# Loading and semaphore bookkeeping for the expert weight slabs of the first two expert slots

A Trainium2 kernel in raw Bass, reviewed for correctness before it was run.

## The reference

~~~python
import math
import jax, jax.numpy as jnp
from jax import lax
import numpy as np
D_MODEL = 1024
BATCH = 1
SEQ = 256
DEPTH = 2
MEM_LEN = 256
EPS = 1e-6
SB_HEADS = 8
SB_HEAD_DIM = 64
SB_WIDTH = SB_HEADS * SB_HEAD_DIM
SB_BLOCK = 128
GLA_HEADS = 4
GLA_DK = 64
GLA_DV = 128
GLA_KW = GLA_HEADS * GLA_DK
GLA_VW = GLA_HEADS * GLA_DV
GLA_GATE_RANK = 16
GLA_GATE_TAU = 16.0
GLA_CHUNK = 64
CA_HEADS = 4
CA_HEAD_DIM = 128
CA_WIDTH = CA_HEADS * CA_HEAD_DIM
N_BRANCH = 3
IN_SPLITS = (SB_WIDTH, SB_WIDTH, SB_WIDTH, GLA_KW, GLA_KW, GLA_VW, GLA_GATE_RANK, GLA_VW, CA_WIDTH, N_BRANCH * D_MODEL)
IN_WIDTH = 3 * SB_WIDTH + 2 * GLA_KW + 2 * GLA_VW + GLA_GATE_RANK + CA_WIDTH + N_BRANCH * D_MODEL
D_FF = 2816
N_EXPERTS = 8
TOP_K = 2
D_FF_EXPERT = 3584
N_DENSE = (DEPTH + 1) // 2
N_MOE = DEPTH // 2
kernel_name = 'hybrid_sb_gla_memxattn_moe_trunk'
def rms_norm(x, g):
    xf = x.astype(jnp.float32)
    y = xf * lax.rsqrt(jnp.mean(xf * xf, axis=-1, keepdims=True) + EPS)
    return (y * g.astype(jnp.float32)).astype(x.dtype)
def split_heads(t, n):
    b, s, w = t.shape
    return t.reshape(b, s, n, w // n).transpose(0, 2, 1, 3)
def merge_heads(t):
    b, h, s, d = t.shape
    return t.transpose(0, 2, 1, 3).reshape(b, s, h * d)
def stick_breaking_attention(q, k, v):
    s_len, d = q.shape[2], q.shape[3]
    scale = d ** -0.5
    outs = []
    for i in range(s_len // SB_BLOCK):
        q0 = i * SB_BLOCK
        q1 = q0 + SB_BLOCK
        qb = q[:, :, q0:q1].astype(jnp.float32)
        kb = k[:, :, :q1].astype(jnp.float32)
        z = jnp.einsum('bhtd,bhsd->bhts', qb, kb) * scale
        causal = jnp.arange(q1)[None, :] < jnp.arange(q0, q1)[:, None]
        log_beta = jax.nn.log_sigmoid(z)
        log_1m_beta = jnp.where(causal, log_beta - z, 0.0)
        tail = lax.cumsum(log_1m_beta, axis=3, reverse=True) - log_1m_beta
        w = jnp.where(causal, jnp.exp(log_beta + tail), 0.0)
        outs.append(jnp.einsum('bhts,bhsd->bhtd', w.astype(v.dtype), v[:, :, :q1]))
    return jnp.concatenate(outs, axis=2)
def gla_chunked(q, k, v, log_a):
    b_, h_, s_len, dk = q.shape
    dv = v.shape[-1]
    c = GLA_CHUNK
    n = s_len // c
    qf = q.astype(jnp.float32).reshape(b_, h_, n, c, dk) * (dk ** -0.5)
    kf = k.astype(jnp.float32).reshape(b_, h_, n, c, dk)
    vf = v.astype(jnp.float32).reshape(b_, h_, n, c, dv)
    cum = jnp.cumsum(log_a.astype(jnp.float32).reshape(b_, h_, n, c, dk), axis=3)
    cum_last = cum[:, :, :, -1:, :]
    q_dec = qf * jnp.exp(cum)
    k_inv = kf * jnp.exp(-cum)
    k_end = kf * jnp.exp(cum_last - cum)
    tri = jnp.tril(jnp.ones((c, c), dtype=bool))
    scores = jnp.where(tri, jnp.einsum('bhnid,bhnjd->bhnij', q_dec, k_inv), 0.0)
    o_intra = jnp.einsum('bhnij,bhnjv->bhniv', scores, vf)
    kv_chunk = jnp.einsum('bhnjd,bhnjv->bhndv', k_end, vf)
    decay_chunk = jnp.exp(cum_last[:, :, :, 0, :])
    def step(state, inp):
        dec, kv = inp
        return dec[..., None] * state + kv, state
    _, states = lax.scan(step, jnp.zeros((b_, h_, dk, dv), jnp.float32),
                         (jnp.moveaxis(decay_chunk, 2, 0), jnp.moveaxis(kv_chunk, 2, 0)))
    states = jnp.moveaxis(states, 0, 2)
    o_inter = jnp.einsum('bhnid,bhndv->bhniv', q_dec, states)
    return (o_intra + o_inter).reshape(b_, h_, s_len, dv).astype(v.dtype)
def memory_cross_attention(q, mk, mv):
    d = q.shape[-1]
    s = jnp.einsum('bhtd,bhmd->bhtm', q.astype(jnp.float32), mk.astype(jnp.float32)) * (d ** -0.5)
    p = jax.nn.softmax(s, axis=-1)
    return jnp.einsum('bhtm,bhmd->bhtd', p.astype(mv.dtype), mv)
def hybrid_mixer(x, mem, norm_g, w_in, sb_q_g, sb_k_g, gla_a_up, gla_a_b, gla_o_g, ca_q_g, ca_k_g,
                 mem_norm_g, w_mem_kv, w_br_sb, w_br_gla, w_br_ca, w_out):
    b_, s_len, dm = x.shape
    h = rms_norm(x, norm_g)
    proj = h @ w_in
    offsets = np.cumsum(IN_SPLITS)[:-1].tolist()
    sb_q, sb_k, sb_v, g_q, g_k, g_v, g_a, g_r, ca_q, gates = jnp.split(proj, offsets, axis=-1)
    q_a = rms_norm(split_heads(sb_q, SB_HEADS), sb_q_g)
    k_a = rms_norm(split_heads(sb_k, SB_HEADS), sb_k_g)
    o_a = merge_heads(stick_breaking_attention(q_a, k_a, split_heads(sb_v, SB_HEADS)))
    log_a = jax.nn.log_sigmoid((g_a @ gla_a_up + gla_a_b).astype(jnp.float32)) / GLA_GATE_TAU
    o_b = gla_chunked(split_heads(g_q, GLA_HEADS), split_heads(g_k, GLA_HEADS),
                      split_heads(g_v, GLA_HEADS), split_heads(log_a, GLA_HEADS))
    o_b = merge_heads(rms_norm(o_b, gla_o_g)) * jax.nn.silu(g_r)
    mkv = rms_norm(mem, mem_norm_g) @ w_mem_kv
    m_k, m_v = jnp.split(mkv, 2, axis=-1)
    q_c = rms_norm(split_heads(ca_q, CA_HEADS), ca_q_g)
    k_c = rms_norm(split_heads(m_k, CA_HEADS), ca_k_g)
    o_c = merge_heads(memory_cross_attention(q_c, k_c, split_heads(m_v, CA_HEADS)))
    g = jax.nn.sigmoid(gates.astype(jnp.float32)).astype(x.dtype).reshape(b_, s_len, N_BRANCH, dm)
    merged = g[:, :, 0] * (o_a @ w_br_sb) + g[:, :, 1] * (o_b @ w_br_gla) + g[:, :, 2] * (o_c @ w_br_ca)
    return merged @ w_out
def swiglu(h, w_gate_up, w_down):
    gt, up = jnp.split(h @ w_gate_up, 2, axis=-1)
    return (jax.nn.silu(gt) * up) @ w_down
def moe_swiglu(h, w_router, w_gate_up, w_down):
    b_, s_len, dm = h.shape
    t = h.reshape(-1, dm)
    logits = (t @ w_router).astype(jnp.float32)
    top_val, top_idx = lax.top_k(logits, TOP_K)
    top_w = jax.nn.softmax(top_val, axis=-1)
    combine = jnp.sum(jax.nn.one_hot(top_idx, N_EXPERTS, dtype=jnp.float32) * top_w[..., None], axis=1)
    combine = combine.astype(t.dtype)
    y = jnp.zeros_like(t)
    for e in range(N_EXPERTS):
        y = y + combine[:, e:e + 1] * swiglu(t, w_gate_up[e], w_down[e])
    return y.reshape(b_, s_len, dm)
def setup_inputs(seed: int = 0) -> dict:
    key = jax.random.key(seed)
    ks = jax.random.split(key, 24)
    f32 = jnp.float32
    L = DEPTH
    def nrm(k, shape, fan_in):
        return jax.random.normal(k, shape, f32) * (fan_in ** -0.5)
    def gain(k, shape):
        return 1.0 + 0.1 * jax.random.normal(k, shape, f32)
    return {
        'x': jax.random.normal(ks[0], (BATCH, SEQ, D_MODEL), f32),
        'mem': jax.random.normal(ks[1], (BATCH, MEM_LEN, D_MODEL), f32),
        'mix_norm_g': gain(ks[2], (L, D_MODEL)),
        'w_in': nrm(ks[3], (L, D_MODEL, IN_WIDTH), D_MODEL),
        'sb_q_g': gain(ks[4], (L, SB_HEAD_DIM)),
        'sb_k_g': gain(ks[5], (L, SB_HEAD_DIM)),
        'gla_a_up': nrm(ks[6], (L, GLA_GATE_RANK, GLA_KW), GLA_GATE_RANK),
        'gla_a_b': 0.1 * jax.random.normal(ks[7], (L, GLA_KW), f32),
        'gla_o_g': gain(ks[8], (L, GLA_DV)),
        'ca_q_g': gain(ks[9], (L, CA_HEAD_DIM)),
        'ca_k_g': gain(ks[10], (L, CA_HEAD_DIM)),
        'mem_norm_g': gain(ks[11], (L, D_MODEL)),
        'w_mem_kv': nrm(ks[12], (L, D_MODEL, 2 * CA_WIDTH), D_MODEL),
        'w_br_sb': nrm(ks[13], (L, SB_WIDTH, D_MODEL), SB_WIDTH),
        'w_br_gla': nrm(ks[14], (L, GLA_VW, D_MODEL), GLA_VW),
        'w_br_ca': nrm(ks[15], (L, CA_WIDTH, D_MODEL), CA_WIDTH),
        'w_out': nrm(ks[16], (L, D_MODEL, D_MODEL), D_MODEL),
        'ffn_norm_g': gain(ks[17], (L, D_MODEL)),
        'ff_w_gate_up': nrm(ks[18], (N_DENSE, D_MODEL, 2 * D_FF), D_MODEL),
        'ff_w_down': nrm(ks[19], (N_DENSE, D_FF, D_MODEL), D_FF),
        'moe_w_router': nrm(ks[20], (N_MOE, D_MODEL, N_EXPERTS), D_MODEL),
        'moe_w_gate_up': nrm(ks[21], (N_MOE, N_EXPERTS, D_MODEL, 2 * D_FF_EXPERT), D_MODEL),
        'moe_w_down': nrm(ks[22], (N_MOE, N_EXPERTS, D_FF_EXPERT, D_MODEL), D_FF_EXPERT),
    }
def reference(x, mem, mix_norm_g, w_in, sb_q_g, sb_k_g, gla_a_up, gla_a_b, gla_o_g, ca_q_g, ca_k_g,
              mem_norm_g, w_mem_kv, w_br_sb, w_br_gla, w_br_ca, w_out, ffn_norm_g,
              ff_w_gate_up, ff_w_down, moe_w_router, moe_w_gate_up, moe_w_down):
    for layer in range(DEPTH):
        x = x + hybrid_mixer(x, mem, mix_norm_g[layer], w_in[layer], sb_q_g[layer], sb_k_g[layer],
                             gla_a_up[layer], gla_a_b[layer], gla_o_g[layer], ca_q_g[layer], ca_k_g[layer],
                             mem_norm_g[layer], w_mem_kv[layer], w_br_sb[layer], w_br_gla[layer],
                             w_br_ca[layer], w_out[layer])
        h = rms_norm(x, ffn_norm_g[layer])
        j = layer // 2
        if layer % 2 == 0:
            x = x + swiglu(h, ff_w_gate_up[j], ff_w_down[j])
        else:
            x = x + moe_swiglu(h, moe_w_router[j], moe_w_gate_up[j], moe_w_down[j])
    return x
_drawn_inputs = setup_inputs
def setup_inputs(seed=0):
    import zlib
    import numpy as np
    out = dict(_drawn_inputs(seed))
    spreads = {}
    factors = {'ca_q_g': 2.844}
    for name, (base, spread) in spreads.items():
        noise = np.random.default_rng([zlib.crc32(name.encode()), seed]).standard_normal(out[name].shape)
        drawn = base * np.exp(spread * noise) if base else spread * noise
        out[name] = __import__('jax').numpy.asarray(drawn.astype(out[name].dtype))
    for name, factor in factors.items():
        out[name] = (out[name] * factor).astype(out[name].dtype)
    return out
~~~

## The kernel before

This version passed the check below.

Parts that the change does not touch are left out, as marked.

~~~python
from contextlib import ExitStack
import concourse.bass as bass
from concourse import mybir
F32 = mybir.dt.float32
F32R = mybir.dt.float32r
I32 = mybir.dt.int32
U32 = mybir.dt.uint32
ALU = mybir.AluOpType
ACT = mybir.ActivationFunctionType
AX = mybir.AxisListType
P = 128
SEQ, DM, MEM = 256, 1024, 256
NT = SEQ // P
KT = DM // P
LAYERS = 2
EPS = 1e-6
BW = 512
SB_HEADS, SB_DH = 8, 64
GLA_HEADS, GLA_DK, GLA_DV, GLA_CHUNK, GATE_RANK, GATE_TAU = 4, 64, 128, 64, 16, 16.0
CA_HEADS, CA_DH = 4, 128
BRANCHES = 3
D_FF, EXPERTS, D_EXP = 2816, 8, 3584
C_SBQ, C_SBK, C_SBV, C_GQK, C_GV = 0, BW, 2 * BW, 3 * BW, 4 * BW
C_GA = C_GV + GLA_HEADS * GLA_DV
C_GR = C_GA + GATE_RANK
C_CAQ = C_GR + GLA_HEADS * GLA_DV
C_GATE = C_CAQ + CA_HEADS * CA_DH
SLAB = 1024
RAW, SPLIT = 5, 5
AHEAD = SPLIT - 1
CA_DELAY = 4
GROUP = 4
EXP_SLAB = 2048
EXP_RAW, LOAD = 21, 3
SINGLE = 3 * EXP_RAW
FF_BLOCKS = [(c, min(BW, D_FF - c)) for c in range(0, D_FF, BW)]
FF_PARTS = [FF_BLOCKS[:3], FF_BLOCKS[3:]]
FF_KT = 3 * BW // P
STEP = [(c, min(DM, D_EXP - c)) for c in range(0, D_EXP, DM)]
STEPS = len(STEP)
GU = [KT * 2 * w // EXP_SLAB for _, w in STEP]
DN = [w // P * DM // EXP_SLAB for _, w in STEP]
EXP_SLABS = sum(GU) + sum(DN)
HT = DM // P
LANE, LANES = 32, 4
OUT = DM // LANES
HT_END = STEP[-1][1] // P
assert EXP_SLABS % EXP_RAW == 0 and EXP_RAW % LOAD == 0
def blocks_of(i):
    return BLOCKS_AT[i] if type(i) is int and i < len(BLOCKS_AT) else FEW_BLOCKS
def column(n):
    return slice(n, n + 1) if type(n) is int else bass.ds(n, 1)
def is_first(i):
    return type(i) is int and i == 0
WIDE_BLOCKS, FEW_BLOCKS = 3, 2
CAP, FEW = WIDE_BLOCKS * LANE, FEW_BLOCKS * LANE
BLOCKS_AT = (3, 2, 3, 2, 3, 3, 2)
FEW_SLOTS = EXPERTS - BLOCKS_AT.count(WIDE_BLOCKS)
RANK_OF_SLOT = (0, 1, 5, 2, 6, 7, 3, 4)
OVER = 6
SLOTS = EXPERTS + OVER
TURNS = 4
BIAS = 32
GAINS = 16 * LAYERS * 10
class Product:
    def __init__(self, name, layer, kind, lhs, slabs, width, banks, taker):
        self.name, self.layer, self.kind, self.lhs = name, layer, kind, lhs
        self.slabs, self.width, self.banks, self.taker = slabs, width, banks, taker
        n = len(slabs)
        if name.startswith("branch") or name == "out":
            sizes = [min(GROUP, n - i) for i in range(0, n, GROUP)]
        elif name == "ff_down":
            sizes = [GROUP] + [1] * (n - 2 * GROUP) + [GROUP]
        else:
            sizes = [1] * n
        self.set_groups(sizes, {i for i, k in enumerate(sizes) if k > 1})
    def set_groups(self, sizes, by_tile):
        self.groups = [range(sum(sizes[:i]), sum(sizes[:i + 1])) for i in range(len(sizes))]
        self.by_tile = by_tile
def product_table(w_in, w_mem_kv, w_br, w_out, ff_gu, ff_down):
    table = []
    def add(name, layer, kind, lhs, slabs, width, banks, taker):
        p = Product(name, layer, kind, lhs, slabs, width, banks, taker)
        p.first = sum(len(q.slabs) for q in table)
        p.end = p.first + len(slabs)
        p.before = [q for q in table if q.banks & banks][-3:]
        p.nth = sum(q.taker == taker for q in table) + 1
        table.append(p)
    pairs = [frozenset((0, 1)), frozenset((2, 3))]
    four = frozenset(range(4))
    turn = [0]
    def cols(name, layer, w, c, width, lhs, taker, pair=None):
        if pair is None:
            pair = turn[0] % 2
            turn[0] += 1
        v = w.rearrange("(k p) n -> p k n", p=P)[:, :, c:c + width]
        if width < 256:
            slabs = [v]
        else:
            n = SLAB // width
            slabs = [v[:, k:k + n, :] for k in range(0, KT, n)]
        add(name, layer, "cols", lhs, slabs, width, pairs[pair], taker)
    def rows(name, layer, w, r, n, lhs, banks):
        slabs = [w[r + P * k:r + P * (k + 1), :] for k in range(n)]
        add(name, layer, "rows", lhs, slabs, DM, banks, "rows")
    for l in range(LAYERS):
        cols("mem_k", l, w_mem_kv[l], 0, BW, "xt0", "act")
        for name, c in (("sb_q", C_SBQ), ("sb_k", C_SBK), ("sb_v", C_SBV)):
            cols(name, l, w_in[l], c, BW, "xt1", "act")
        cols("mem_v", l, w_mem_kv[l], BW, BW, "xt0", "act")
        for name, c, width in (("gla_qk", C_GQK, BW), ("ca_q", C_CAQ, BW), ("gla_v", C_GV, BW),
                               ("gla_a", C_GA, GATE_RANK), ("gla_r", C_GR, BW)):
            cols(name, l, w_in[l], c, width, "xt1", "act")
        for b in range(BRANCHES):
            for h in range(2):
                cols(f"gate{h}", l, w_in[l], C_GATE + b * DM + h * BW, BW, "xt1", "act")
            rows(f"branch{b}", l, w_br[b][l], 0, 4, f"ot{b % 2}", four)
        rows("out", l, w_out[l], 0, KT, "xt0", four)
        if l == 0:
            for part in FF_PARTS:
                for c, width in part:
                    cols("ff_gate", l, ff_gu, c, width, "xt0", "act", 0)
                    cols("ff_up", l, ff_gu, D_FF + c, width, "xt0", "dve", 1)
                rows("ff_down", l, ff_down, part[0][0], sum(x[1] for x in part) // P, "ht", four)
    [p for p in table if p.name == "ff_gate"][0].set_groups([GROUP], {0})
    return table
def trunk(nc, x_in, mem_in, mix_norm_g, w_in, sb_q_g, sb_k_g, gla_a_up, gla_a_b, gla_o_g, ca_q_g,
          ca_k_g, mem_norm_g, w_mem_kv, w_br_sb, w_br_gla, w_br_ca, w_out, ffn_norm_g, ff_gate_up,
          ff_down, moe_router, moe_slabs, out):
    table = product_table(w_in, w_mem_kv, (w_br_sb, w_br_gla, w_br_ca), w_out, ff_gate_up[0],
                          ff_down[0])
    flat = [s for p in table for s in p.slabs]
    PRE = len(flat)
    tokens = x_in[0].rearrange("(t p) d -> p t d", p=P)
    memory_in = mem_in[0].rearrange("(t p) d -> p t d", p=P)
    result = out[0].rearrange("(t p) d -> p t d", p=P)
    with ExitStack() as ctx:
        def sb(name, shape, dt=F32):
            return ctx.enter_context(nc.sbuf_tensor(name, shape, dt))
        def sem(name):
            return ctx.enter_context(nc.semaphore(name))
        xs = sb("xs", [P, NT, DM])
        head_gains = sb("head_gains", [P, LAYERS, 5])
        gaT = sb("gaT", [BIAS + 1, SEQ])
        ms = sb("ms", [P, 8])
        rstd = sb("rstd", [P, 8])
        hms, hrs = sb("hms", [P, 16]), sb("hrs", [P, 16])
        half = sb("half", [P, 16])
        nms, nrstd = sb("nms", [P, NT]), sb("nrstd", [P, NT])
        mem_rstd = sb("mem_rstd", [P, NT])
        ident = sb("ident", [P, P])
        neg_tri = sb("neg_tri", [P, P])
        neg_one = sb("neg_one", [P, P])
        cum_tri = sb("cum_tri", [P, P])
        rev_tri = sb("rev_tri", [P, P])
        token_no = sb("token_no", [P, NT, 2])
        slot_i = sb("slot_i", [1, 1 + EXPERTS + OVER], I32)
        topu = sb("topu", [P, NT, EXPERTS], U32)
        token_of = sb("token_of", [P, 1], I32)
        route_w = sb("route_w", [P, KT, EXPERTS])
        with ExitStack() as trunk_only:
            def early(name, shape, dt=F32):
                return trunk_only.enter_context(nc.sbuf_tensor(name, shape, dt))
            qT = early("qT", [P, 4, SEQ])
            kT = early("kT", [P, 4, SEQ])
            sv = early("sv", [P, NT, BW])
            gqk = early("gqk", [P, NT, BW])
            tok = early("tok", [P, NT, BW])
            sq = early("sq", [P, NT, BW])
# ... lines 170 to 184 left out
            a_up = early("a_up", [BIAS + 1, LAYERS, GLA_HEADS * GLA_DK])
        exp_raw = sb("exp_raw", [P, EXP_RAW, EXP_SLAB])
        with nc.sbuf_tensor("xg_tok", [P, DM], F32) as xg_tok:
            pass
# ... lines 189 to 194 left out
        small = sb("small", [P, 1536])
        exp_slots = [exp_raw[:, n, :] for n in range(EXP_RAW)]
        route_x = exp_raw[:, 19, :].rearrange("p (t k c) -> p t k c", t=NT, k=KT)
        xt1 = r1[:, 0:4096].rearrange("p (s k t) -> p s k t", s=2, k=KT)
# ... lines 199 to 230 left out
        E = EXPERTS
# ... lines 232 to 246 left out
        pa = ctx.enter_context(nc.psum_tensor("pa", [P, 4 * BW], F32))
        ps = ctx.enter_context(nc.psum_tensor("ps", [P, 4 * BW], F32))
# ... lines 249 to 287 left out
        stored, tail_scattered = sem("stored"), sem("tail_scattered")
        first_ready = [sem(f"first_ready{i}") for i in range(EXP_RAW)]
        more_ready = [sem(f"more_ready{i}") for i in range(EXP_RAW // LOAD)]
        end_ready = [sem(f"end_ready{i}") for i in range(LOAD)]
        END = EXP_SLABS - LOAD
        def load_ready(i, j):
            if j % EXP_RAW == END % EXP_RAW:
                return i * 16
            return i * (16 * EXP_SLABS // EXP_RAW) + 16 * (j // EXP_RAW)
        def wait_slab(pe, i, j):
            if type(i) is int and i * EXP_SLABS + j < SINGLE:
                pe.wait_ge(first_ready[j % EXP_RAW], 16 * ((i * EXP_SLABS + j) // EXP_RAW + 1))
            elif j >= END:
                pe.wait_ge(end_ready[j - END], i * 16 + 16)
            elif j % LOAD == 0:
                pe.wait_ge(more_ready[j % EXP_RAW // LOAD], load_ready(i, j))
        def lanes_wide(s):
            return STEP[s][1] // LANES
# ... lines 306 to 327 left out
        h_rows = nc.dram_tensor("h_rows", [SEQ, DM], F32)
# ... lines 329 to 369 left out
        NORMED = ("mem_k", "sb_q", "sb_k", "ca_q")
# ... lines 371 to 375 left out
                    side()
                    continue
                if g == 0:
                    edge("first")
                side()
                side()
                final = g == len(p.groups) - 1
                if p.kind == "rows" and final:
                    take(0)
                    edge("tile0")
                splits_until(s + 1)
                if final and first_out(p):
                    edge("tile1")
                    take(1)
                splits_until(s + 2)
                side()
                if final and not first_out(p):
                    edge("tile1")
                side()
                if p.kind == "rows" and final and not first_out(p):
                    take(1)
                splits_until(s + 3)
        def pause(n):
            for _ in range(n):
                yield
        def after_norm(p):
            return p is first_gate
        def last_out(p):
            return p.name == "out" and p.layer == LAYERS - 1
        def first_out(p):
            return p.name == "out" and p.layer == 0
        LEFT, RIGHT = slice(0, BW), slice(BW, DM)
        LEFT_K, RIGHT_K = slice(0, KT // 2), slice(KT // 2, KT)
        start_x = [a[:, :, :].rearrange("p t c -> p (t c)") for a in (tok, sq)]
        def turned_half(t, half):
            return ps[:, t * DM:(t + 1) * DM][:, half].rearrange("p (k t) -> p k t", t=P)
        def nth_of(name, l):
            return [p.nth for p in table if p.name == name and p.layer == l][0]
        def acts_before(p):
            return sum(q.taker == "act" for q in table[:table.index(p)])
        def residual(name, l, t):
            q = [q for q in table if q.name == name and q.layer == l][-1]
            return NT * (q.nth - 1) + t + 1
        def head_number(p):
            return [q for q in table if q.name in NORMED].index(p) + 1
        def head_dim(p):
            return SB_DH if p.name in ("sb_q", "sb_k") else CA_DH
        def hidden_before(p):
            return sum(len(FF_PARTS[i]) for i in range([q for q in table if q.name == "ff_down"]
                                                       .index(p)))
        def hidden_tile(p):
            c = [q for q in table if q.name == "ff_up"].index(p)
            part = [x for x in FF_PARTS if FF_BLOCKS[c] in x][0]
            return (FF_BLOCKS[c][0] - part[0][0]) // P
        @block.sync
        def _(sp):
            sp.dma_start(hn[:, 0, :], memory_in[:, 0, :]).then_inc(first_tile[0], 16)
            sp.dma_start(gain[:, :], mem_norm_g[0].rearrange("(o d) -> o d", o=1)
                         .broadcast_to([P, DM])).then_inc(first_gain, 16)
            sp.dma_start(hn[:, 1, :], memory_in[:, 1, :]).then_inc(first_tile[1], 16)
            EARLY = {20: 1, 16: 1, 15: 1, 13: 1, 12: 1, 10: 1, 4: 1, 3: 1, 2: 1, 1: 2}
            branch1 = [p for p in table if p.name == "branch1"][-1]
            last_gate = [p for p in table if p.name == "gate1"][-1]
            def first_slabs():
                for j in (0, 1, 2, 3, 4, 20, 5, 6, 7, 17, 18, 9, 10, 11, 12, 13, 14, 15, 8, 16, 19):
                    if j == 0:
                        sp.wait_ge(branch_lo, BRANCHES + 1)
                    elif j == 1:
                        sp.wait_ge(branch_lo, BRANCHES + 2)
                    elif j == 4:
                        sp.wait_ge(ca_max, LAYERS)
                    elif j == 20:
                        sp.wait_ge(slab_used, branch1.end)
                    elif j == 5:
                        sp.wait_ge(branch_lo, BRANCHES + 3)
                    elif j == 17:
                        sp.wait_ge(slab_used, last_gate.end)
                    elif j == 9:
                        sp.wait_ge(lo_ready, PRE)
                    elif j == 11:
                        sp.wait_ge(slab_used, PRE)
                    elif j == 8:
                        sp.wait_ge(norm_done, NT * 3 * LAYERS)
                    elif j == 19:
                        sp.wait_ge(route_logit, NT)
                    sp.dma_start(exp_slots[j], moe_slabs[0, j // LOAD, :, j % LOAD, :])\
                        .then_inc(first_ready[j], 16)
                    yield
            def single_slabs(e, i, js):
                for j in js:
                    sp.wait_ge(slab_used, i * EXP_SLABS + (PRE + j + 1 - EXP_RAW))
                    sp.dma_start(exp_slots[j % EXP_RAW], moe_slabs[bass.ds(e, 1), j // LOAD, :, j % LOAD, :]
                                 .rearrange("e p n -> (e p) n"))\
                        .then_inc(first_ready[j % EXP_RAW], 16)
            def expert_slabs(e, i, begin=0):
                for j in range(begin, END, LOAD):
                    sp.wait_ge(slab_used, i * EXP_SLABS + (PRE + j + LOAD - EXP_RAW))
                    n = j % EXP_RAW
                    sp.dma_start(exp_raw[:, n:n + LOAD, :].rearrange("p a n -> p (a n)"),
                                 moe_slabs[bass.ds(e, 1), j // LOAD]
                                 .rearrange("e p a n -> (e p) (a n)"))\
                        .then_inc(more_ready[n // LOAD], 16)
                for j in range(END, EXP_SLABS):
                    sp.wait_ge(slab_used, i * EXP_SLABS + (PRE + j + 1 - EXP_RAW))
                    sp.dma_start(exp_slots[j % EXP_RAW], moe_slabs[bass.ds(e, 1), j // LOAD, :, j % LOAD, :]
                                 .rearrange("e p n -> (e p) n"))\
                        .then_inc(end_ready[j - END], 16)
            first = first_slabs()
            for s, src in enumerate(flat):
                if s == 2:
                    sp.dma_start(xs[:, :, :], tokens).then_inc(x_loaded, 16)
                if s == 8 * RAW:
                    sp.dma_start(route_w[:, :, :], moe_router[0].rearrange("(k p) n -> p k n", p=P))\
                        .then_inc(route_loaded, 16)
                if s >= RAW:
                    sp.wait_ge(lo_ready, s - RAW + 1)
                dst = raw_slot(s)[:, 0:sizes[s]]
                if len(src.shape) == 3:
                    dst = dst.rearrange("p (k n) -> p k n", k=src.shape[1])
                sp.dma_start(dst, src).then_inc(raw_ready[s % RAW], 16)
                for _ in range(EARLY.get(PRE - s, 0)):
                    next(first)
            for _ in first:
                pass
            for n in range(EXP_RAW // LOAD):
                sp.sem_inc(more_ready[n], load_ready(1, n * LOAD) if n * LOAD < END % EXP_RAW else 16)
            for n in range(LOAD):
                sp.sem_inc(end_ready[n], 16)
            single_slabs(0, 0, range(EXP_RAW, EXP_SLABS))
            sp.wait_ge(r_table, 1)
            slots = sp.value_load(slot_i[0:1, 0:1], min_val=EXPERTS, max_val=SLOTS)
            e = sp.value_load(slot_i[0:1, 2:3], min_val=0, max_val=EXPERTS - 1)
            single_slabs(e, 1, range(EXP_RAW))
            expert_slabs(e, 1, EXP_RAW)
            with sp.Fori(2, slots) as i:
                e = sp.value_load(slot_i[0:1, bass.ds(i + 1, 1)], min_val=0, max_val=EXPERTS - 1)
                expert_slabs(e, i)
            for t in range(NT):
                sp.wait_ge(added, slots * NT + (t + 1))
                sp.dma_start(result[:, t, :], xs[:, t, :]).then_inc(stored, 16)
            sp.wait_ge(stored, NT * 16)
        @block.gpsimd
        def _(pool):
            steps = 0
            def link(ins):
                nonlocal steps
                steps += 1
                ins.then_inc(pool_step, 1)
                pool.wait_ge(pool_step, steps)
            gain_order = [g[l] for l in range(LAYERS) for g in (mem_norm_g, mix_norm_g, ffn_norm_g)]
            def load_gain(k):
                pool.wait_ge(norm_done, NT * k)
                pool.dma_start(gain[:, :], gain_order[k].rearrange("(o d) -> o d", o=1)
                               .broadcast_to([P, DM])).then_inc(gain_loaded, 16)
            def start():
                link(pool.memset(half[:, :], -0.5))
                link(pool.memset(ident[:, :], 0.0))
                pool.affine_select(out=ident[:, :], in_=ident[:, :], compare_op=ALU.not_equal,
                                   fill=1.0, base=0, pattern=[[-1, P]], channel_multiplier=1)\
                    .then_inc(consts, 1)
                pool.wait_ge(consts, 1)
                load_gain(1)
                inverse_root(mem_rstd)
            def mixer_constants():
                link(pool.memset(a_up[:, :, :], 0.0))
                for l in range(LAYERS):
                    for i, (g, n) in enumerate(((sb_q_g, SB_DH), (sb_k_g, SB_DH), (gla_o_g, GLA_DV),
                                                (ca_q_g, CA_DH), (ca_k_g, CA_DH))):
                        for r in range(0, P, n):
                            pool.dma_start(head_gains[r:r + n, l, i:i + 1],
                                           g[l].rearrange("(d o) -> d o", o=1),
                                           allow_slow_non_contiguous=True).then_inc(gains_loaded, 16)
                    for r in (0, GATE_RANK):
                        pool.dma_start(a_up[r:r + GATE_RANK, l, :], gla_a_up[l])\
                            .then_inc(gains_loaded, 16)
                    pool.dma_start(a_up[BIAS:BIAS + 1, l, :], gla_a_b[l]
                                   .rearrange("(o d) -> o d", o=1)).then_inc(gains_loaded, 16)
                link(pool.memset(gaT[:, :], 0.0))
                link(pool.memset(gaT[BIAS:BIAS + 1, :], 1.0))
                link(pool.memset(neg_tri[:, :], -1.0))
                link(pool.memset(neg_one[:, :], -1.0))
                link(pool.memset(cum_tri[:, :], 1.0 / GATE_TAU))
                link(pool.memset(rev_tri[:, :], 1.0 / GATE_TAU))
                link(pool.affine_select(out=neg_tri[:, :], in_=neg_tri[:, :], compare_op=ALU.is_ge,
                                        fill=0.0, base=0, pattern=[[-1, P]], channel_multiplier=1))
                link(pool.affine_select(out=cum_tri[:, :], in_=cum_tri[:, :], compare_op=ALU.is_ge,
                                        fill=0.0, base=0, pattern=[[1, P]], channel_multiplier=-1))
                link(pool.affine_select(out=rev_tri[:, :], in_=rev_tri[:, :], compare_op=ALU.is_gt,
                                        fill=0.0, base=0, pattern=[[-1, P]], channel_multiplier=1))
                link(pool.memset(cum_tri[0:GLA_CHUNK, GLA_CHUNK:P], 0.0))
                pool.memset(rev_tri[GLA_CHUNK:P, 0:GLA_CHUNK], 0.0).then_inc(consts, 1)
                pool.wait_ge(consts, 2)
            norms = 0
            def inverse_root(rstd=nrstd):
                nonlocal norms
                for t in range(NT):
                    norms += 1
                    pool.wait_ge(norm_ms, norms)
                    pool.tensor_tensor(rstd[:, t:t + 1], nms[:, t:t + 1], half[:, 0:1], ALU.pow)\
                        .then_inc(norm_rs, 1)
                    pool.wait_ge(norm_rs, norms)
            def memory(l):
                inverse_root()
                load_gain(3 * l + 1)
                yield
                yield
            def x_norm(l):
                inverse_root()
                if l == 0:
                    mixer_constants()
                load_gain(3 * l + 2)
            def x_turn(l):
                yield
                yield
                yield
            def ffn_norm(l):
                inverse_root()
                load_gain(3 * l + 3)
                pool.wait_ge(turn_ready, NT * TURNS * (l + 1))
                pool.dma_start(hn[:, :, :], memory_in).then_inc(mem_reloaded, 16)
            def product(p, side, finish):
                for _ in p.slabs:
                    side()
                if p.name in NORMED:
                    finish("head")
                    head_norm(NT * BW // head_dim(p), hrs, hms)
            heads = 0
            def head_norm(n, dst, src):
                nonlocal heads
                heads += 1
                pool.wait_ge(head_ms, heads)
                pool.tensor_tensor(dst[:, 0:n], src[:, 0:n], half[:, 0:n], ALU.pow)\
                    .then_inc(head_rs, 1)
                pool.wait_ge(head_rs, heads)
            def head_work():
                yield
                yield
                yield
                yield
            def sb_work(l):
                for c in range(SB_HEADS // 2):
                    k = 4 * l + c
                    pool.wait_ge(sb_uu, k + 1)
                    link(pool.affine_select(out=sb_u[:, :, 0:P], in_=sb_u[:, :, 0:P],
                                            compare_op=ALU.is_gt, fill=0.0, base=0,
                                            pattern=[[0, 2], [1, P]], channel_multiplier=-1))
                    pool.affine_select(out=sb_u[:, :, SEQ:SEQ + P], in_=sb_u[:, :, SEQ:SEQ + P],
                                       compare_op=ALU.is_gt, fill=0.0, base=0,
                                       pattern=[[0, 2], [1, P]], channel_multiplier=-1)\
                        .then_inc(sb_um, 1)
                    pool.wait_ge(sb_um, k + 1)
                    yield
                    yield
                    yield
                    pool.wait_ge(sb_exp, k + 1)
                    link(pool.affine_select(out=sb_w[:, :, 0:P], in_=sb_w[:, :, 0:P],
                                            compare_op=ALU.is_gt, fill=0.0, base=0,
                                            pattern=[[0, 2], [1, P]], channel_multiplier=-1))
                    pool.affine_select(out=sb_w[:, :, SEQ:SEQ + P], in_=sb_w[:, :, SEQ:SEQ + P],
# ... lines 635 to 697 left out
            def fetch_tokens(i):
                pool.wait_ge(token_ready, i + 1)
                pool.sem_inc(token_seen, 1)
                pool.indirect_dma_start(
                    out=xg_tok[:, :], out_offset=None, in_=h_rows[:, :],
# ... lines 703 to 710 left out
        def _(act):
# ... lines 712 to 992 left out
            def output(n, blocks):
                act.wait_ge(slab_used, n * EXP_SLABS + PRE)
                act.activation(yf[:, 0:blocks * OUT], ps[:, 0:blocks * OUT], ACT.Copy)\
                    .then_inc(y_ready, 1)
            def expert(i, blocks, blocks_ago, blocks_next):
                used = i * EXP_SLABS + PRE
                def hidden(s):
                    act.wait_ge(e_turned, i * STEPS + (s + 1))
# ... lines 1001 to 1030 left out
        def _(dve):
# ... lines 1032 to 1071 left out
            def turned(dst, banks, t):
# ... lines 1073 to 1080 left out
                if banks is ps and t == NT - 1:
                    dve.wait_ge(turn_lo, turns)
                    dve.sem_inc(side_free, 1)
            def start():
                nonlocal norms
# ... lines 1086 to 1122 left out
            def ffn_norm(l):
                nonlocal norms
                mean_square(1)
                dve.wait_ge(route_h, 2 * NT)
                dve.sem_inc(norm_done, NT)
                norms += NT
            def route_gain(l, t, half):
# ... lines 1130 to 1154 left out
            def take(p, t):
# ... lines 1156 to 1195 left out
                if b == 0:
                    dve.sem_inc(merge_step, 1)
                else:
                    dve.tensor_tensor(hn[:, t, :], hn[:, t, :], gates[:, t, :], ALU.add)\
                        .then_inc(merge_step, 1)
                    dve.wait_ge(merge_step, NT * (BRANCHES * p.layer + b) + t + 1)
            def product(p, side, finish):
# ... lines 1203 to 1210 left out
                if p.name == "ff_up":
# ... lines 1212 to 1214 left out
                    for t in range(NT):
# ... lines 1216 to 1222 left out
                        else:
                            link(ins)
                    dve.sem_inc(ff_h, 1)
            heads = 0
            def mean_squares(n, dh, ms):
# ... lines 1228 to 1236 left out
            def head_work(p):
# ... lines 1238 to 1252 left out
                for t in range(NT):
# ... lines 1254 to 1260 left out
                    else:
                        link(ins)
                dve.sem_inc(side_free, 1)
                yield
            def sb_work(l):
                for c in range(SB_HEADS // 2):
# ... lines 1267 to 1272 left out
                    dve.wait_ge(sb_uu, k + 1)
                    dve.sem_inc(side_free, 1)
                    yield
                    dve.wait_ge(sb_u_hi, k + 1)
# ... lines 1277 to 1282 left out
                    dve.wait_ge(sb_min, k + 1)
                    dve.sem_inc(side_free, 1)
                    yield
                    yield
                    visit()
                    dve.wait_ge(sb_hi, k + 1)
                    link(dve.tensor_tensor(ot[0][:, 1, c, :], ps[:, 0:SEQ],
                                           ot[0][:, 0, c, :].bitcast(F32), ALU.subtract))
                    dve.sem_inc(side_free, 1)
                    yield
                dve.sem_inc(branch_lo, 1)
            def gla_work(l):
                visit()
# ... lines 1296 to 1299 left out
                dve.wait_ge(gla_la, l + 1)
                dve.sem_inc(side_free, 1)
                yield
                yield
                visit()
                dve.wait_ge(gla_exp, l + 1)
                dve.sem_inc(side_free, 1)
                link(dve.tensor_tensor(kend, gqk[:, :, 256:512], erev, ALU.mult))
                yield
                visit()
                for t in range(NT):
# ... lines 1311 to 1314 left out
                    link(dve.tensor_tensor(kiT[:, :, cols], v[:, 1], einvT[:, :, cols], ALU.mult))
                dve.sem_inc(gla_dec, 1)
                dve.sem_inc(side_free, 1)
                yield
                yield
                visit()
                for c in range(3):
# ... lines 1322 to 1327 left out
                    for b in range(2):
                        link(dve.scalar_tensor_tensor(
                            out=state[:, c, b, :], in0=state[:, c - 1, b, :],
                            scalar=ecT[:, b, last:last + 1], in1=kv[:, b, :], op0=ALU.mult,
                            op1=ALU.add))
                dve.sem_inc(gla_state, 1)
                dve.wait_ge(gla_sc, l + 1)
                dve.sem_inc(side_free, 1)
                yield
                yield
                visit()
                dve.wait_ge(gla_o, l + 1)
                dve.sem_inc(side_free, 1)
                mean_squares(GLA_HEADS, GLA_DV, ms)
                k = heads
# ... lines 1343 to 1353 left out
                for t in range(NT):
                    cols = slice(t * P, (t + 1) * P)
                    dve.wait_ge(gla_hi, NT * l + t + 1)
                    link(dve.scalar_tensor_tensor(
# ... lines 1358 to 1360 left out
                        op0=ALU.mult, op1=ALU.subtract))
                dve.sem_inc(side_free, 1)
                dve.sem_inc(branch_lo, 1)
                yield
            def ca_work(l):
# ... lines 1366 to 1374 left out
                dve.wait_ge(ca_exp, l + 1)
                dve.sem_inc(side_free, 1)
                link(dve.reciprocal(rstd[:, 0:n], rstd[:, 0:n]))
                yield
# ... lines 1379 to 1386 left out
                dve.wait_ge(ca_ptv, l + 1)
                dve.sem_inc(side_free, 1)
                yield
                yield
                visit()
                dve.wait_ge(ca_hi, l + 1)
                link(dve.tensor_tensor(ot[0][:, 1, :, :].rearrange("p h t -> p (h t)"),
                                       ps[:, 0:2 * BW],
                                       ot[0][:, 0, :, :].rearrange("p h t -> p (h t)").bitcast(F32),
                                       ALU.subtract))
                dve.sem_inc(side_free, 1)
                dve.sem_inc(branch_lo, 1)
                yield
            blocks = 0
            def ff_work(width, k0):
# ... lines 1402 to 1413 left out
                dve.wait_ge(ff_lo, NT * blocks)
                dve.sem_inc(side_free, 1)
                yield
            def side_work(p):
# ... lines 1418 to 1460 left out
            def slot_tables():
                dve.sem_inc(added, NT)
                link(dve.memset(ozero, 0.0))
                link(dve.memset(slot_comb, 0.0))
# ... lines 1465 to 1538 left out
            def expert(i, blocks, blocks_next):
                used = i * EXP_SLABS + PRE
                def hidden(s):
                    dve.wait_ge(e_turned, i * STEPS + (s + 1))
# ... lines 1543 to 1578 left out
        def _(pe):
# ... lines 1580 to 2005 left out
            def expert(i, blocks, blocks_ago):
                j = 0
                def gate_and_up(s, part):
# ... lines 2009 to 2011 left out
                    for q in part:
                        wait_slab(pe, i, j)
                        for kk in range(n):
# ... lines 2015 to 2017 left out
                            for b in range(blocks):
                                for g in range(LANES):
                                    c = kk * LANES * w + g * w
                                    ins = mm(lane(pa, g)[:, b * BW:b * BW + w],
                                             xf[:, k, b * LANE:(b + 1) * LANE],
                                             exp_slots[j % EXP_RAW][:, c:c + w],
                                             k == 0, k == KT - 1)
                        ins.then_inc(slab_used, 1)
# ... lines 2026 to 2036 left out
                def down(s, part):
# ... lines 2038 to 2041 left out
                    for q in part:
                        wait_slab(pe, i, j)
                        for kk in range(n):
                            k = q * n + kk
                            h, a = k // tiles, k % tiles
                            for b in range(blocks):
                                for g in range(LANES):
                                    c = kk * DM + g * OUT
                                    ins = mm(lane(ps, g)[:, b * OUT:(b + 1) * OUT],
                                             hf[:, s % 2, b * tiles + a, h * LANE:(h + 1) * LANE],
                                             exp_slots[j % EXP_RAW][:, c:c + OUT],
                                             s == 0 and k == 0 and b * OUT % BW == 0,
                                             s == STEPS - 1 and k == HT_END - 1)
# ... lines 2055 to 2103 left out
_INS = ["x", "mem", "mix_norm_g", "w_in", "sb_q_g", "sb_k_g", "gla_a_up", "gla_a_b", "gla_o_g",
        "ca_q_g", "ca_k_g", "mem_norm_g", "w_mem_kv", "w_br_sb", "w_br_gla", "w_br_ca", "w_out",
        "ffn_norm_g", "ff_w_gate_up", "ff_w_down", "moe_w_router"]
def expert_slabs_in_order(gate_up, down):
    import numpy as np
    slabs = np.empty((EXPERTS, EXP_SLABS, P, EXP_SLAB), gate_up.dtype)
    j = 0
    def put(rows):
# ... lines 2112 to 2128 left out
    rows_of_down(STEPS - 1)
    slabs = slabs.reshape(EXPERTS, EXP_SLABS // LOAD, LOAD, P, EXP_SLAB)
    return np.ascontiguousarray(slabs.transpose(0, 1, 3, 2, 4))
def kernel(**inputs):
# ... lines 2133 to 2137 left out
    for name in _INS + ["moe_slabs"]:
# ... lines 2139 to 2144 left out
        args.append(nc.dram_tensor(f"in_{name}", a.shape, mybir.dt.from_np(a.dtype),
                                   kind="ExternalInput").ap())
    out = nc.dram_tensor("out", [1, SEQ, DM], F32, kind="ExternalOutput").ap()
# ... lines 2148 to 2150 left out
~~~

## The change

The first two expert slots now fetch all their weight slabs one at a time, each slab signalling its own `first_ready` semaphore. Before, the second slot switched to three-slab loads halfway through. `SINGLE` becomes `SINGLE_SLOTS * EXP_SLABS`, and the `more_ready` and `end_ready` semaphores are advanced up front so that the grouped loads starting at slot 2 count on as if the earlier slots had used them. Finer loads let TensorE start on the second slot's slabs as each one lands.

~~~diff
--- before.py
+++ after.py
@@ -31,17 +31,18 @@
 CA_DELAY = 4
 GROUP = 4
 EXP_SLAB = 2048
 EXP_RAW, LOAD = 21, 3
-SINGLE = 3 * EXP_RAW
+SINGLE_SLOTS = 2
 FF_BLOCKS = [(c, min(BW, D_FF - c)) for c in range(0, D_FF, BW)]
 FF_PARTS = [FF_BLOCKS[:3], FF_BLOCKS[3:]]
 FF_KT = 3 * BW // P
 STEP = [(c, min(DM, D_EXP - c)) for c in range(0, D_EXP, DM)]
 STEPS = len(STEP)
 GU = [KT * 2 * w // EXP_SLAB for _, w in STEP]
 DN = [w // P * DM // EXP_SLAB for _, w in STEP]
 EXP_SLABS = sum(GU) + sum(DN)
+SINGLE = SINGLE_SLOTS * EXP_SLABS
 HT = DM // P
 LANE, LANES = 32, 4
 OUT = DM // LANES
 HT_END = STEP[-1][1] // P
@@ -497,17 +498,16 @@
                     next(first)
             for _ in first:
                 pass
             for n in range(EXP_RAW // LOAD):
-                sp.sem_inc(more_ready[n], load_ready(1, n * LOAD) if n * LOAD < END % EXP_RAW else 16)
+                sp.sem_inc(more_ready[n], load_ready(SINGLE_SLOTS, n * LOAD))
             for n in range(LOAD):
-                sp.sem_inc(end_ready[n], 16)
+                sp.sem_inc(end_ready[n], SINGLE_SLOTS * 16)
             single_slabs(0, 0, range(EXP_RAW, EXP_SLABS))
             sp.wait_ge(r_table, 1)
             slots = sp.value_load(slot_i[0:1, 0:1], min_val=EXPERTS, max_val=SLOTS)
             e = sp.value_load(slot_i[0:1, 2:3], min_val=0, max_val=EXPERTS - 1)
-            single_slabs(e, 1, range(EXP_RAW))
-            expert_slabs(e, 1, EXP_RAW)
+            single_slabs(e, 1, range(EXP_SLABS))
             with sp.Fori(2, slots) as i:
                 e = sp.value_load(slot_i[0:1, bass.ds(i + 1, 1)], min_val=0, max_val=EXPERTS - 1)
                 expert_slabs(e, i)
             for t in range(NT):
~~~

## The check

The check is the build for the chip, then a run in the instruction-level simulator with its race detector on. The run must end, and the outputs must be finite and agree with the reference within bounds. The ways it can end:

A. it passes
B. a data race: two accesses to the same memory (SBUF, PSUM or DRAM) that nothing orders, a PSUM bank conflict among them
C. a semaphore race: a wait that different increments can meet, or an increment or clear that is not ordered with a wait and can change what the wait sees
D. deadlock or hang: instructions wait on each other for ever, whether the build finds the cycle, the simulator stops, or the run times out
E. NaN or inf turns up in an output or on the way
F. wrong values: finite, but they differ from the reference by more than the check allows
G. a read of memory that was never written or still holds another tile's data, or an access out of bounds
H. the build refuses the kernel: no space, an operand or instruction that the hardware rules do not allow, or a check of the builder such as low-precision accumulation
I. the chip stops the program with an error

## The review, before the run

**Constants.** `STEP` has widths 1024, 1024, 1024 and 512, so `GU` is 8, 8, 8, 4 and `DN` is 4, 4, 4, 2. `EXP_SLABS` is 42, `EXP_RAW` is 21, `END` is 39 and `END % EXP_RAW` is 18. `SINGLE` moves from 63 to 84, which covers slots 0 and 1 entirely.

**`first_ready`, slots 0 and 1.** Each semaphore receives 16 from `first_slabs`, 16 from slot 0's second round, and 32 from `single_slabs(e, 1, range(EXP_SLABS))`. The PE waits are `16 * ((i * EXP_SLABS + j) // EXP_RAW + 1)`: 16, 32, 48 and 64. They match one for one. Safe, provided slot 1 is a Python int on PE, which the old `SINGLE` of 63 already required.

**Buffer reuse.** `single_slabs` waits for `slab_used` at `i * EXP_SLABS + PRE + j + 1 - EXP_RAW`, the last use of the same ring place. `expert_slabs` waits for the same bound plus the group. For slot 2, j = 0 that is PRE + 66, the end of slot 1's slabs 21 to 23. No load overwrites a slab still being read, so the write-after-read direction is safe.

**`end_ready`.** The seed is now 32. Slot 2 waits for `i * 16 + 16` = 48, which needs its own 16. Correct.

**`more_ready`, groups 0 to 5.** This is the place that deserves the least trust. `load_ready(i, j)` is the threshold that PE waits for, so it is the count after load (i, j) has landed.

- The old seed, `load_ready(1, n * LOAD)` = 32, was right. Slot 1's first round came through `first_ready` and had to be counted as already done. Slot 1's second round then added 16, giving 48, and slot 2's j = 0 wait of 64 needed its own DMA.
- After the change no grouped load runs in slot 1, so the seed must stand for the state at the end of slot 1: `load_ready(1, EXP_RAW)` = 48.
- The new seed is `load_ready(2, n * LOAD)` = 2 * 32 = 64. That is exactly the threshold of slot 2's first wait, so `pe.wait_ge(more_ready[0], 64)` passes before slot 2's DMA has contributed anything.

**`more_ready`, group 6.** The seed is `load_ready(2, 18)` = 32. The slot 2, j = 18 wait is also 32, while the correct seed is 16. The same error of one load.

**Consequence.** In slot 2, PE passes the wait for slabs 0 to 2 on the seed alone and reads `exp_slots[0..2]` in `gate_and_up`. The SP DMA into `exp_raw[:, 0:3, :]` may still be in flight. It is ordered after slot 1's use of the place, but nothing orders its completion before this read.

The offset never heals. At j = 21 the wait is 80, which the seed plus load (2, 0) meets, not load (2, 21). Every later grouped wait is one load behind.

PE increments `slab_used` after those early reads, so SP may issue load (2, 21) on the same semaphore while (2, 0) is still in flight. The increments of two loads could then meet one wait. That is a semaphore ambiguity too, but it comes later than the first unordered read.

Timing does not excuse this. A grouped load is 3 MiB, about 9 µs at the HBM rate in the Trainium skill's "DMA: Bandwidth & Descriptors". PE may well reach the slab first and multiply slot 1's leftover weights. Without a race detector the symptom would be wrong values.

**Other outcomes.** The ring has been written many times by then, so there is no uninitialised read and the stale data are finite. Thresholds are reached early, never too late, so there is no deadlock. Shapes, access patterns and allocation are those of the old `single_slabs`, so the build should accept them. Numerics are untouched.

Chances: A 4%, B 76%, C 11%, D 2%, E 1%, F 4%, G 1%, H 1%, I 0%.

Forecast: B.

## The result

The version failed with a data race.

~~~text
RaceCondition: Single-core race (core 0)
READ(exp_raw) without proper synchronization with prior op WRITE(exp_raw) that updates more_ready0 to 80, but this READ only waited on more_ready0 >= 0. The prior op is SDMA packets on HWDGE queue of SP (qSPDynamicHW) engines 0,1,2,3,4,5,6,7,8,9,10,11,12,13,14,15 (#317 on engine 0).
Prior Instruction I-891 :  SP DMACopy out=[dt.float32@exp_raw_set:[[43008, 128], [1, 6144]], R64[SP_bcreg0_lo:SP_bcreg0_hi]] in=[dt.float32@in_moe_slabs_set:R[SP_tmp_889][[6144, 128], [1, 6144]], R64[SP_bcreg0_lo:SP_bcreg0_hi]] queue=qSPDynamicHW mode=Copy oob_is_err=True cce_op=AluOpType.bypass single_packet=False ant_dge_precooked=True  update:S[more_ready0]+=16
Current Instruction I-9785 :  PE Matmult wait:S[more_ready0]>=64 out=[dt.float32@pa_set:[[2048, 32], [1, 512]]] in=[dt.float32@exp_raw_set:[[43008, 128], [1, 512]], dt.float32@xf_set:[[768, 128], [1, 32]]] start_tensor_calc=True stop_tensor_calc=False tile_size=(128, 32) tile_position=(0, 0) 
~~~

## The repair

A later version passed the same check. Against the failing version:

~~~diff
--- before.py
+++ after.py
@@ -493,19 +493,19 @@
                 dst = raw_slot(s)[:, 0:sizes[s]]
                 if len(src.shape) == 3:
                     dst = dst.rearrange("p (k n) -> p k n", k=src.shape[1])
                 sp.dma_start(dst, src).then_inc(raw_ready[s % RAW], 16)
                 for _ in range(EARLY.get(PRE - s, 0)):
                     next(first)
             for _ in first:
                 pass
             for n in range(EXP_RAW // LOAD):
-                sp.sem_inc(more_ready[n], load_ready(SINGLE_SLOTS, n * LOAD))
+                sp.sem_inc(more_ready[n], load_ready(SINGLE_SLOTS, n * LOAD) - 16)
             for n in range(LOAD):
                 sp.sem_inc(end_ready[n], SINGLE_SLOTS * 16)
             single_slabs(0, 0, range(EXP_RAW, EXP_SLABS))
             sp.wait_ge(r_table, 1)
             slots = sp.value_load(slot_i[0:1, 0:1], min_val=EXPERTS, max_val=SLOTS)
             e = sp.value_load(slot_i[0:1, 2:3], min_val=0, max_val=EXPERTS - 1)
             single_slabs(e, 1, range(EXP_SLABS))
             with sp.Fori(2, slots) as i:
                 e = sp.value_load(slot_i[0:1, bass.ds(i + 1, 1)], min_val=0, max_val=EXPERTS - 1)
~~~

## Why

The fault is the amount added in advance to `more_ready`:

`sp.sem_inc(more_ready[n], load_ready(SINGLE_SLOTS, n * LOAD))`

`load_ready(i, j)` is the value PE waits for before it reads grouped load (i, j). It is the count after that load has landed. The advance must leave the semaphore where it stands just before slot 2's first grouped load, which is 16 lower.

With `EXP_SLABS` 42 and `EXP_RAW` 21, the sums for group 0 are:

- PE's wait for slot 2, j = 0 is `load_ready(2, 0)` = 2 * 32 = 64.
- The old advance was `load_ready(1, 0)` = 32. `expert_slabs(e, 1, EXP_RAW)` added 16 for j = 21, which made 48. Slot 2's own load brought it to 64.
- The new advance is 64. The change also removed slot 1's grouped load, since `single_slabs(e, 1, range(EXP_SLABS))` signals only `first_ready`. Slot 2's load therefore takes the count from 64 to 80.

The tool's message carries both numbers. The write "updates more_ready0 to 80". Only `expert_slabs` adds to `more_ready` after the advance, 16 at a time, so 80 marks the first such load on group 0: trip i = 2, j = 0. The reader is a PE Matmult with `wait:S[more_ready0]>=64`. Group 0's waits are 32i for j = 0 and 32i + 16 for j = 21, so 64 belongs to i = 2, j = 0 alone.

That wait was meant to cover this very write, and the advance meets it by itself. Nothing else makes PE wait for the load. `slab_used` orders earlier reads before the load, but not the load's arrival before the next read.

Group 6 has the same error: the advance is `load_ready(2, 18)` = 32 and so is the wait. The tool named group 0 only.

The repair changes one expression, to `load_ready(SINGLE_SLOTS, n * LOAD) - 16`. The advances become 48 for groups 0 to 5 and 16 for group 6.

- Slot 2, j = 0: 48 + 16 = 64, so the wait needs its own load.
- Slot 2, j = 21: 64 + 16 = 80, again its own load.
- Slot 3, j = 0: 80 + 16 = 96. The counts stay aligned.
- Group 6, slot 2: 16 + 16 = 32, again its own load.

This cures the fault and does not merely silence the check, because each grouped wait now depends on the DMA it guards. It also keeps one load at a time in flight per semaphore: SP's next load into a group waits for `slab_used`, which PE now advances only after the previous load has landed.

The repair leaves `SINGLE`, the `end_ready` advance of `SINGLE_SLOTS * 16` and the single loads of slot 1 as they were, and that version passed. None of them is wrong in itself; the single loads bear on the fault in that they replaced slot 1's grouped loads, which used to add 16 to `more_ready` of groups 0 to 5.

Two things are not settled. The message says the read "only waited on more_ready0 >= 0" while the instruction shows 64; how the detector arrives at the zero is not shown. Nor is it shown whether the values would have been wrong, since no result of the comparison with the reference is shown for the failing version.

## On a chip

The fault is real on a chip as well: by the code, PE's wait for 64 passes on the advance alone, so TensorE may multiply slot 1's leftover weights, or a partly landed mix, and give finite wrong sums. The Trainium skill's "DMA: Bandwidth & Descriptors" says that data has surely landed only when that DMA's own full increment has arrived, and that DMAs need not complete in issue order. Whether the load would in fact be late is a matter of timing that no run above shows.

## The review in hindsight

The review was right in both cause and letter. The deciding step was to read `load_ready` as "the count after load (i, j) has landed" and to set the new advance beside the first wait that follows it: "The new seed is `load_ready(2, n * LOAD)` = 2 * 32 = 64. That is exactly the threshold of slot 2's first wait". It also worked out why the old advance of 32 had been correct, namely that slot 1's second round then added 16, so the change appeared as a lost contribution and not only as a new constant.

Its correct values, 48 and 16, are those the repair produces. It kept the ordering through `slab_used` apart from the ordering through `more_ready`, and so did not take the safe write-after-read direction for the missing read-after-write one. It also placed the semaphore ambiguity after the first unordered read, which agrees with the tool's first report.

## What to carry to other kernels

When a semaphore is advanced by hand to stand for transfers that took another path, compare the advance with the first wait that follows: it must fall short by exactly the increments still to come from the transfers up to and including the one being waited for. A function that gives the wait's threshold gives the count after a load, so its value for the load being waited for is one load too high as a starting value. When a change removes loads that used to add to a semaphore, redo the whole sum, and check separately that the buffer is free before the write and that the write has landed before the read.
